# A change to a kernel

A Trainium2 kernel in raw Bass. Each change is traced through the code before it is run; then its result is given, and at the end why.

## The inputs

From the reference program:

~~~python
D_MODEL = 1024
BATCH = 1
SEQ = 256
DEPTH = 1
N_META = 16
EPS = 1e-6
D_HY = 512
HY_GROUPS = 8
HY_SHORT = 3
HY_EMB = 33
HY_BANDS = (HY_EMB - 1) // 2
HY_FFN = 64
HY_TARGET = 1e-2
HY_DECAY_HI = 0.3
HY_DECAY_LO = 1.5
D_RG = 1024
RG_HEADS = 8
RG_HEAD_DIM = D_RG // RG_HEADS
RG_CONV = 4
RG_C = 8.0
PEER_HEADS = 8
N_KEYS = 128
N_EXPERTS = N_KEYS * N_KEYS
D_KEY = 256
D_HALF = D_KEY // 2
PEER_TOPK = 16
PEER_CHUNK = 16
D_IN = 3 * D_HY + 2 * D_RG + 2 * D_MODEL
DEPTH_2 = 2
N_A = DEPTH_2 // 2
N_B = DEPTH_2 - N_A
HEAD_DIM = 64
CHUNK = 128
N_SG = 12
SG_WIDTH = N_SG * HEAD_DIM
DIL_PAIRS = ((128, 1), (512, 4), (2048, 16))
HEADS_PER_DIL = 4
N_DIL_HEADS = HEADS_PER_DIL * len(DIL_PAIRS)
DIL_Q_WIDTH = N_DIL_HEADS * HEAD_DIM
DIL_OUT_WIDTH = HEADS_PER_DIL * HEAD_DIM
N_MEM = 256
MEM_HEADS = 4
MEM_WIDTH = MEM_HEADS * HEAD_DIM
N_EXPERTS_2 = 16
N_EXPERT_GROUPS = 4
EXPERTS_PER_GROUP = N_EXPERTS_2 // N_EXPERT_GROUPS
TOP_K = 2
D_EXPERT = 1024
MOE_BLOCK = 128
def setup_inputs(seed=0):
    out = dict(first_inputs(seed))
    for name, value in second_inputs(seed + 1).items():
        if name != "x":
            out[name + "_2"] = value
    return out
def setup_inputs(seed=0):
    import zlib
    import numpy as np
    out = dict(_drawn_inputs(seed))
    spreads = {}
    factors = {'rg_gate_b': 4.338, 'sg_ln_g_2': 8.0, 'sg_ln_b_2': 8.0, 'hy_freq': 2.734}
    for name, (base, spread) in spreads.items():
        noise = np.random.default_rng([zlib.crc32(name.encode()), seed]).standard_normal(out[name].shape)
        drawn = base * np.exp(spread * noise) if base else spread * noise
        out[name] = __import__('jax').numpy.asarray(drawn.astype(out[name].dtype))
    for name, factor in factors.items():
        out[name] = (out[name] * factor).astype(out[name].dtype)
    return out
~~~

## The kernel

This version passes the check below. Parts that the changes do not touch are left out, as marked.

~~~python
import math
from contextlib import ExitStack
import numpy as np
import concourse.bass as bass
from concourse import mybir
F32 = mybir.dt.float32
U32 = mybir.dt.uint32
ALU = mybir.AluOpType
ACT = mybir.ActivationFunctionType
X_AXIS = mybir.AxisListType.X
P = 128
D = 1024
DC = D // P
T = 256
TT = T // P
# ... lines 16 to 47 left out
NE = 16
# ... lines 49 to 51 left out
LN_EPS = 1e-5
# ... lines 53 to 65 left out
class Room:
    def __init__(self, total, at=0):
        self.total, self.at = total, at
    def take(self, n):
        o = self.at
        self.at += n
        assert self.at <= self.total, (self.at, self.total)
        return o
class Count:
    def __init__(self, sem):
        self.sem, self.n = sem, 0
# ... lines 77 to 85 left out
def keep_busy(pe, bank, ident, n):
    for _ in range(n):
        pe.matmul(bank[:, 0:P], ident, ident, start=True, stop=True)
# ... lines 89 to 91 left out
class MemoryHeads:
    def __init__(self, K, sem, tile, xt, qt, sb, pt, stats, out, turn_banks, query_bank, score_banks, p_banks, value_bank):
        cut = K.cut
        self.K, self.tile, self.out = K, tile, out
        self.turn_banks, self.query_bank, self.score_banks = turn_banks, query_bank, score_banks
        self.p_banks, self.value_bank = p_banks, value_bank
        self.XT = cut(xt, P, DC, P)
        self.QT = cut(qt, P, MEM_PAIRS, P)
        self.SB = cut(sb, P, 2, MEM_PAIRS, T)
        self.PT = cut(pt, P, 2, MEM_PAIRS * 2, P)
        self.NEGM, self.LSUM, self.RL = (cut(stats + n * MEM_H, P, MEM_PAIRS, 2) for n in range(3))
        self.LSUM_ALL, self.RL_ALL = (cut(stats + n * MEM_H, P, MEM_H) for n in (1, 2))
        self.s_mm = sem("heads_x_turned_queries_scores_p_turned_values")
        self.s_act = sem("heads_xT_qT_exps_pT")
        self.s_vec = sem("heads_max_out")
    def tensor_turn(self, pe):
        K, t = self.K, self.tile
        for n in range(2):
            for c in range(4):
                m = pe.transpose(K.bank[self.turn_banks[n]][:, c * P:(c + 1) * P], K.h_res[:, t, (4 * n + c) * P:(4 * n + c + 1) * P], K.ident)
            m.then_inc(self.s_mm, 1)
# ... lines 113 to 118 left out
        K = self.K
# ... lines 120 to 131 left out
        K = self.K
# ... lines 133 to 140 left out
        K = self.K
# ... lines 142 to 147 left out
    def scalar_exps(self, act, a):
        for j in range(2):
            act.wait_ge(self.s_vec, H_MAX + j + 1)
            for p in range(MEM_PAIRS):
                a.activation(self.SB[:, j, p, :], self.SB[:, j, p, :], ACT.Exp, bias=self.NEGM[:, p, j:j + 1],
                             accum_out=self.LSUM[:, p, j:j + 1]).then_inc(self.s_act, 1)
    def tensor_p_turned(self, te, pe):
        K = self.K
# ... lines 156 to 168 left out
        K = self.K
# ... lines 170 to 184 left out
def front_stage(K):
    nc, cut, bank, sem, d, ident, H = K.nc, K.cut, K.bank, K.sem, K.dram, K.ident, K.h_res
    v, a, pe = nc.vector, nc.scalar, nc.tensor
    R = TOPK
# ... lines 189 to 195 left out
    at = Room(K.cols)
# ... lines 197 to 206 left out
    SM = cut(at.take(290), P, 290)
# ... lines 208 to 235 left out
    YHY = cut(hc + HT * L, P, HT, T)
# ... lines 237 to 251 left out
    SS, RSTD = SM[:, 280:283], SM[:, 284:287]
# ... lines 253 to 262 left out
    XT = [cut(base, P, DC, P) for base in (gatew + 2 * D, tail + 2 * DC * T)]
# ... lines 264 to 281 left out
    EXPS = cut(scan + DC * D + 4 * R, P, 4, R)
# ... lines 283 to 292 left out
    IOTA = cut(at.take(R), P, R)
# ... lines 294 to 296 left out
    PSS, PMS, PROOT, NEG, FSS = few[:, 0:4], few[:, 4:6], few[:, 6:8], few[:, 8:9], few[:, 10:12]
    WARM = few[:, 12:13]
# ... lines 299 to 322 left out
    MEMORY = [(layer, kind, i) for layer in range(2) for kind in range(2) for i in range(2)]
# ... lines 324 to 352 left out
    s_sq, s_root, s_nT, s_turn = sem("mix_squares"), sem("mix_root"), sem("mix_nT"), sem("mix_turned")
    s_ms, s_xn = sem("mix_meansq"), sem("mix_xn")
    s_sq1, s_rstd, s_xnm, s_nTa = (sem("mix_" + n) for n in ("squares_by_vector", "rstd", "xn_meta", "nT_by_scalar"))
    s_mm, s_ev = sem("mix_proj_mm"), sem("mix_proj")
# ... lines 357 to 364 left out
    s_hom, s_hg, s_rom, s_mg, s_wm, s_res = (sem("mix_" + n) for n in (
# ... lines 366 to 369 left out
    s_psq, s_pms, s_proot, s_xf, s_tr, s_xt = (sem("peer_" + n) for n in ("squares", "meansq", "root", "xn", "turned", "xT"))
# ... lines 371 to 377 left out
    K.s_win_q, K.s_a0 = K.lasting_sem("att0_win_q_in"), K.lasting_sem("att0_tile0_gate_mm")
    s_win_a = sem("att0_win_a_in")
    K.s_win = {n: K.lasting_sem(f"att0_win_{n}_in") for n in "bc"}
# ... lines 381 to 383 left out
    with nc.Block() as block:
# ... lines 385 to 476 left out
        def _(act):
# ... lines 478 to 492 left out
            def tile_out(n):
# ... lines 494 to 500 left out
                else:
                    t, m = divmod(n - T_G2, LATE_TILES)
                    a.activation(G2[:, m, t * P:(t + 1) * P], bank[n % 2][:, 0:P], ACT.Sigmoid,
                                 bias=col("pbias", T_G2 + m)).then_inc(s_ev, 1)
# ... lines 505 to 586 left out
            def root(t):
                for n in range(2):
                    act.wait_ge(s_res, 2 * t + n + 1)
                    a.activation(JUNK[t][:, n, :], H[:, t, n * 512:(n + 1) * 512], ACT.Square,
                                 accum_out=PSS[:, 2 * t + n:2 * t + n + 1]).then_inc(s_psq, 1)
# ... lines 592 to 608 left out
            def memory_out(j):
                layer, kind, i = MEMORY[j]
# ... lines 611 to 618 left out
            def final_squares(t):
                act.wait_ge(s_s, NQ)
                act.wait_ge(s_kvm, NM_JOBS)
                for n in range(2):
                    act.wait_ge(s_h, 2 * t + n + 1)
                    a.activation(PROD[:, n * 512:(n + 1) * 512], H[:, t, n * 512:(n + 1) * 512], ACT.Square,
                                 accum_out=PSS[:, 2 * t + n:2 * t + n + 1]).then_inc(s_psq, 1)
# ... lines 626 to 690 left out
        def _(te):
# ... lines 692 to 851 left out
            def memory(j):
                layer, kind, i = MEMORY[j]
# ... lines 854 to 950 left out
        def _(ve):
            ch = Count(K.s_dve)
            ch.n = K.dve_n
            def do(ins):
                ch.by(ins, ve)
# ... lines 956 to 963 left out
            v.tensor_scalar(SS, SS, 1.0 / D, EPS, ALU.mult, ALU.add).then_inc(s_ms, 1)
            ve.wait_ge(s_root, 1)
            v.reciprocal(RSTD, RSTD).then_inc(s_rstd, 1)
            ve.wait_ge(s_rstd, 1)
            for m in range(2):
                v.tensor_scalar(XN[:, m, :], H[:, m, :], RSTD[:, m:m + 1], None, ALU.mult).then_inc(s_xn, 1)
# ... lines 970 to 1111 left out
            for t in range(HT):
# ... lines 1113 to 1115 left out
                low, high = YHY[:, t, 0:n_low], YHY[:, t, n_low:]
# ... lines 1117 to 1132 left out
            def residual(t):
                for n in range(2):
                    ve.wait_ge(s_wm, 2 * t + n + 1)
                    o = H[:, t, n * 512:(n + 1) * 512]
                    v.tensor_tensor(o, o, bank[WO_BANKS[t][n]][:, :], ALU.add).then_inc(s_res, 1)
                ve.wait_ge(s_psq, 2 * t + 2)
                do(v.tensor_tensor(PMS[:, t:t + 1], PSS[:, 2 * t:2 * t + 1], PSS[:, 2 * t + 1:2 * t + 2], ALU.add))
                v.tensor_scalar(PMS[:, t:t + 1], PMS[:, t:t + 1], 1.0 / D, EPS, ALU.mult, ALU.add).then_inc(s_pms, 1)
                ve.wait_ge(s_proot, t + 1)
                do(v.reciprocal(PROOT[:, t:t + 1], PROOT[:, t:t + 1]))
                ve.wait_ge(s_gain, 16)
                v.scalar_tensor_tensor(XF[t], H[:, t, :], PROOT[:, t:t + 1], GF, ALU.mult, ALU.mult).then_inc(s_xf, 1)
# ... lines 1145 to 1161 left out
            both = [P, 2, R, R]
# ... lines 1163 to 1203 left out
            def final_norm(t):
# ... lines 1205 to 1207 left out
                v.scalar_tensor_tensor(H[:, t, :], H[:, t, :], FSS[:, t:t + 1], GL, ALU.mult, ALU.mult).then_inc(s_xf, 1)
# ... lines 1209 to 1268 left out
WIN_Q = KV_COLS
MIX_AT = WIN_Q + DC * MEM_W
MIX_MEM = [MIX_AT + t * (SG_W + MEM_W) + SG_W for t in range(TT)]
# ... lines 1272 to 1285 stand in the diff
        self.GRP, self.BR = (cut(at.take(NE), P, NE) for _ in range(2))
        self.SUMW, self.GWB = (cut(at.take(2 * NE), P, 2 * NE) for _ in range(2))
        self.LGT = cut(at.take(TT * NE), P, TT, NE)
        self.s_in, self.s_cst = sem("router_in"), sem("router_constants")
        self.s_mm, self.s_vec, self.s_xt = sem("router_products"), sem("router_weights_sums_logits_choice"), sem("router_xT_exp")
    def gpsimd_loads(self, pool):
        d = self.K.dram
        pool.dma_start(self.WR, d["w_router"].rearrange("p (c n) -> p c n", c=DC)).then_inc(self.s_in, 16)
        pool.dma_start(self.LNT, d["ln1_cols"][self.layer]).then_inc(self.s_in, 16)
        pool.dma_start(self.BR, d["b_router"].partition_broadcast(P)).then_inc(self.s_in, 16)
# ... lines 1296 to 1303 left out
    def vector_weights(self, ve, do, v):
        full = [P, DC, NE]
        ve.wait_ge(self.s_in, 48)
        do(v.tensor_tensor(self.GWR, self.WR, self.LNT[:, 0, :].unsqueeze(2).to_broadcast(full), ALU.mult))
        do(v.tensor_tensor(self.BWR, self.WR, self.LNT[:, 1, :].unsqueeze(2).to_broadcast(full), ALU.mult))
        do(v.tensor_reduce(self.SUMW[:, 0:NE], self.GWR.rearrange("p c e -> p e c"), X_AXIS, ALU.add))
        v.tensor_reduce(self.SUMW[:, NE:], self.BWR.rearrange("p c e -> p e c"), X_AXIS, ALU.add).then_inc(self.s_vec, 1)
    def tensor_weights(self, te, pe, bank):
        te.wait_ge(self.s_cst, 4)
        te.wait_ge(self.s_vec, WEIGHTS_SUMMED)
        pe.matmul(bank[:, 0:2 * NE], self.ONES, self.SUMW, start=True, stop=True).then_inc(self.s_mm, 1)
# ... lines 1315 to 1338 stand in the diff
        pe.matmul(ranks[:, NE:2 * NE], self.TRI, MSK[:, 1, :], start=True, stop=False)
        pe.matmul(ranks[:, NE:2 * NE], self.ONES, MSK[:, 0, :], start=False, stop=True)
        pe.matmul(ranks[:, 2 * NE:3 * NE], self.ONES, MSK[:, 0, :], start=True, stop=False)
# ... lines 1342 to 1379 stand in the diff
        do(v.tensor_tensor(PAIR[:, :, 3:5], sel[:, :, 0:2], sel[:, :, 2:4], ALU.add))
        do(v.tensor_tensor(PAIR[:, :, 5:6], sel[:, :, 0:1], sel[:, :, 3:4], ALU.add))
        do(v.tensor_reduce(GS8[:, :, 0:NGRP], PAIR.rearrange("p (t g) k -> p t g k", t=TT), X_AXIS, ALU.max))
# ... lines 1383 to 1386 left out
        do(v.tensor_tensor(OH, both(self.GRP), wide(K.GRPF), ALU.not_equal))
        do(v.scalar_tensor_tensor(SEL, OH, -BIG, SEL, ALU.mult, ALU.add))
        for t in range(TT):
            do(v.max(M8[:, t, :], SEL[:, t, :]))
            do(v.max_index(E8[:, t, :], M8[:, t, :], SEL[:, t, :]))
# ... lines 1392 to 1395 left out
        v.tensor_tensor(MSK, TMPA, TMPB, ALU.add).then_inc(self.s_vec, 1)
        ve.wait_ge(self.s_vec, CHOSEN)
    def vector_ranks(self, ve, do, v):
        K = self.K
        ve.wait_ge(self.s_mm, RANKS_MM)
        do(v.scalar_tensor_tensor(K.TMPA, K.bank[7][:, 0:TT * NE].rearrange("p (t e) -> p t e", t=TT), 1.0, K.MSK, ALU.add, ALU.mult))
        do(v.tensor_scalar(K.RK[:, :, 0:NE], K.TMPA, 1.0, None, ALU.subtract))
def gating_stage(K):
    nc, cut, bank, d, ident, H = K.nc, K.cut, K.bank, K.dram, K.ident, K.h_res
# ... lines 1405 to 1411 left out
    OUT = ((4, 5), (0, 1))
# ... lines 1413 to 1415 left out
    low = Room(moe_base(K, MOE_SLOTS), WIN_Q)
    LG = cut(low.take(D), P, D)
    LB = cut(low.take(D), P, D)
    assert low.at == MIX_AT
    MIX = cut(low.take(TT * CW), P, TT, CW)
    SCR = cut(low.take(D), P, D)
    SGO = cut(low.take(SG_W), P, SG_W)
    stats_at = low.take(128)
    stats = cut(stats_at, P, 128)
    MEAN, SS, RSTD = (stats[:, 32 + 4 * n:34 + 4 * n] for n in range(3))
    PART = stats[:, 66:70]
    GMEAN, GSS, GRSTD = (stats[:, 48 + 4 * n:50 + 4 * n] for n in range(3))
    WARM = stats[:, 64:65]
    SGB = stats[:, 72:72 + N_SG]
# ... lines 1430 to 1436 stand in the diff
    sb, qt = at.take(MEM_H * T), at.take(MEM_PAIRS * P)
    heads = MemoryHeads(K, lambda name: sem("tile1_" + name), 1, XT_1, qt, sb, pt, stats_at, cut(MIX_MEM[1], P, MEM_W),
                        (4, 5), 7, (4, 5), (6, 7), 2)
    XT = [cut(XT_0, P, DC, P), heads.XT]
    SGW = cut(at.take(N_SG * P), P, N_SG, P)
    at = Room(moe_base(K, 6), moe_base(K, 7))
    UG = cut(at.take(TT * 2 * SG_W), P, TT, 2 * SG_W)
    SGG = cut(at.take(SG_W), P, SG_W)
    at = Room(moe_base(K, 7), moe_base(K, 9))
    WO = cut(at.take(CC * D), P, CC, D)
    CENT = MIX
    GV = UG[:, :, SG_W:]
    CENTG = MIX[:, :, 0:SG_W]
    K.s_moe_w = [K.lasting_sem(f"moe0_w{i}_in") for i in range(MOE_SLOTS)]
# ... lines 1451 to 1459 left out
    s_mix, s_mt, s_mixt, s_om = sem("mix"), sem("mix_turned"), sem("mixT"), sem("out_mm")
    s_res, s_mean, s_sq, s_var, s_root = (sem(n) for n in ("residual", "mean", "squares", "variance", "root"))
    s_zero = sem("zero")
    with nc.Block() as block:
        @block.sync
        def _(sp):
# ... lines 1466 to 1472 left out
            sp.wait_ge(heads.s_mm, HQ_MM)
            sp.dma_start(LG, d["ln1_g"][0].partition_broadcast(P)).then_inc(s_par, 16)
            sp.dma_start(LB, d["ln1_b"][0].partition_broadcast(P)).then_inc(s_par, 16)
# ... lines 1476 to 1482 left out
            experts(0, 1, 2, 3)
            sp.wait_ge(s_mix, len(GATED))
# ... lines 1485 to 1491 stand in the diff
            router.gpsimd_loads(pool)
            K.clear_stale(pool)
            router.gpsimd(pool, nc.gpsimd, K.IOTA)
# ... lines 1495 to 1498 left out
        def _(act):
# ... lines 1500 to 1507 left out
            def gate_squares(t):
                act.wait_ge(s_gmean, t + 1)
                a.activation(SCR[:, 0:SG_W], GV[:, t, :], ACT.Square, bias=GMEAN[:, t:t + 1],
                             accum_out=GSS[:, t:t + 1]).then_inc(s_gsq, 1)
# ... lines 1512 to 1522 left out
            a.activation(GRSTD, GSS, ACT.Sqrt).then_inc(s_groot, 1)
# ... lines 1524 to 1531 left out
            for n in range(1, 4):
                mix_turned(n)
# ... lines 1534 to 1548 stand in the diff
            def project(kind, i):
                n = job(kind, i)
                if n >= 3:
# ... lines 1552 to 1554 left out
                for c in range(DC):
                    m = pe.matmul(bank[JOB_BANKS[n]][:, :], XT[i][:, c, :], WIN[kind][:, c, :], start=(c == 0), stop=(c == DC - 1))
                m.then_inc(s_pm, 1)
            def mix_turn(n):
                te.wait_ge(*((s_mix, n) if n else (heads.s_vec, H_OUT)))
# ... lines 1560 to 1566 left out
            def out_part(t, n, part):
                for c in MIX_ORDER[part]:
                    m = pe.matmul(bank[OUT[t][n]][:, :], MIXT[:, c, t * P:(t + 1) * P], WO[:, c, n * 512:(n + 1) * 512],
                                  start=(c == MIX_ORDER[0][0]), stop=(c == MIX_ORDER[3][-1]))
                if part == 3:
                    m.then_inc(s_om, 1)
# ... lines 1573 to 1577 left out
            te.wait_ge(router.s_vec, SUMS_READ)
# ... lines 1579 to 1584 left out
            te.wait_ge(heads.s_vec, H_OUT)
# ... lines 1586 to 1595 left out
            for n in range(2):
                out_part(0, n, 0)
            te.wait_ge(s_mixt, 2)
            for n in range(2):
                out_part(0, n, 1)
            mix_turn(2)
            te.wait_ge(s_pj, len(JOBS))
            out_part(1, 0, 0)
            out_part(1, 0, 1)
            mix_turn(3)
            out_part(1, 1, 0)
            out_part(1, 1, 1)
            te.wait_ge(s_mixt, 4)
            for t in range(TT):
# ... lines 1610 to 1616 stand in the diff
            ch.n = K.dve_n
            def do(ins):
                ch.by(ins, ve)
            v.memset(stats[:, 0:72], 0.0).then_inc(s_zero, 1)
            ve.wait_ge(s_zero, 1)
            v.memset(WARM, 1.0).then_inc(s_zero, 1)
            router.vector_weights(ve, do, v)
            ve.wait_ge(heads.s_mm, HX_TURNED + 2)
            for t in range(TT):
                do(v.tensor_scalar(H[:, t, :], H[:, t, :], ALPHA, None, ALU.mult))
            heads.vector_scores(ve, do, v)
            router.vector_sums(ve, v, bank[7])
# ... lines 1629 to 1639 left out
            v.tensor_scalar(GSS, GSS, 1.0 / SG_W, LN_EPS, ALU.mult, ALU.add).then_inc(s_gvar, 1)
# ... lines 1641 to 1659 left out
            gated(0, 2)
            ve.wait_ge(s_pj, len(JOBS))
            gated(1, 0)
# ... lines 1663 to 1688 stand in the diff
    return [K.cut(moe_base(K, slots), P, DC, w) for slots, w in ((8, N_DH * HD), (2, N_DH * HD), (4, N_DH * HD + MEM_W))]
def next_turned(K):
    return K.cut(moe_base(K, 8) + DC * N_DH * HD, P, DC, T)
def dilated_stage(K):
    nc, cut, bank, d, ident, H = K.nc, K.cut, K.bank, K.dram, K.ident, K.h_res
# ... lines 1694 to 1704 left out
    OUT = ((2, 3), (0, 1))
    MIX_CHUNKS, MIX_BANKS = ((2, 3), (0, 1)), (0, 4)
    MKT, MV = K.MKT[1], K.MV[1]
    at = Room(moe_base(K, 4), moe_base(K, 6))
# ... lines 1709 to 1711 left out
    at = Room(moe_base(K, 8), moe_base(K, 9))
    WO = cut(at.take(CC * D), P, CC, D)
    XT = next_turned(K)
    WV, WK, WIN = dilated_weights(K)
    at = Room(moe_base(K, 9), moe_base(K, 10))
    vv = at.take(TT * N_DH * HD)
    VV = cut(vv, P, TT, N_DH * HD)
    oall = at.take(DC * T)
    MIXT = [cut(at.take(2 * T), P, 2, T), cut(vv, P, 2, T)]
    OALL = cut(oall, P, TT, N_DH, HD)
    at = Room(moe_base(K, MOE_SLOTS), ROUTE_COLS + 2 * T + 2 * MEM_W)
# ... lines 1723 to 1725 left out
    PB, CENT = cut(pb, P, 2, TT * T), cut(pb, P, TT, D)
    PT = cut(at.take(2 * 4 * P), P, 2, 4, P)
    MIX = cut(at.take(TT * CW), P, TT, CW)
    LG = cut(at.take(D), P, D)
    LB = cut(at.take(D), P, D)
    stats = cut(at.take(400), P, 400)
# ... lines 1732 to 1738 stand in the diff
    ORDER = [0, 1, 2, 3, DPAIRS, DPAIRS + 1, 4, 5]
    for p in ORDER:
        JOBS += [("k", p)] if p < DPAIRS else []
# ... lines 1742 to 1754 left out
    s_mix, s_mt, s_mixt, s_om = sem("mix"), sem("mix_turned"), sem("mixT"), sem("out_mm")
    s_res, s_mean, s_sq, s_var, s_root = (sem(n) for n in ("residual", "mean", "squares", "variance", "root"))
# ... lines 1757 to 1762 left out
    with nc.Block() as block:
        @block.sync
        def _(sp):
# ... lines 1766 to 1770 left out
            sp.dma_start(LB, d["ln1_b"][1].partition_broadcast(P)).then_inc(s_par, 16)
# ... lines 1772 to 1779 left out
            experts(2, 3, 6)
            sp.wait_ge(s_sm, HEADS)
            sp.wait_ge(s_sc, HEADS)
# ... lines 1783 to 1789 stand in the diff
            router.gpsimd_loads(pool)
            K.clear_stale(pool)
            router.gpsimd(pool, nc.gpsimd, K.IOTA)
        @block.scalar
        def _(act):
# ... lines 1795 to 1804 left out
            def exps(p):
                for h in (2 * p, 2 * p + 1):
# ... lines 1807 to 1809 left out
                    for t in range(TT):
                        ks = keys_of(h, t)
                        act.wait_ge(s_sb, TT * n + t + 1)
                        a.activation(PB[:, h % 2, ks], SB[:, h % 2, ks], ACT.Exp, bias=NEGM[:, t, h:h + 1],
                                     accum_out=LSUM[:, t, h:h + 1]).then_inc(s_ex, 1)
# ... lines 1815 to 1837 left out
            a.activation(lex, lex, ACT.Exp).then_inc(s_le, 1)
            turned(ORDER[-1])
            act.wait_ge(s_zero, 2)
# ... lines 1841 to 1855 stand in the diff
                n = job(kind, i)
                b = bank[n % 2]
                if n >= 2:
# ... lines 1859 to 1866 left out
                for c in range(DC):
                    if kind == "v":
                        to, left, right = b[:, 0:VW], XT[:, c, i // 2 * P:(i // 2 + 1) * P], WV[:, c, i % 2 * VW:(i % 2 + 1) * VW]
# ... lines 1870 to 1893 left out
            def values(p):
                if p == ORDER[0]:
                    te.wait_ge(s_pj, VALUE_JOBS)
                    te.wait_ge(router.s_vec, SUMS_READ)
# ... lines 1898 to 1914 left out
            def out_part(t, n, part):
                for c in MIX_CHUNKS[part]:
                    m = pe.matmul(bank[OUT[t][n]][:, :], MIXT[part][:, c % 2, t * P:(t + 1) * P], WO[:, c, n * 512:(n + 1) * 512],
                                  start=(part == 0 and c == MIX_CHUNKS[0][0]), stop=(part == 1 and c == MIX_CHUNKS[1][-1]))
                if part:
                    m.then_inc(s_om, 1)
# ... lines 1921 to 1941 left out
            out_part(1, 0, 0)
            out_part(1, 1, 0)
            turn(ORDER[-1])
            te.wait_ge(s_sc, HEADS)
            out_part(0, 0, 0)
            values(ORDER[-1])
            out_part(0, 1, 0)
# ... lines 1949 to 1958 stand in the diff
            ch.n = K.dve_n
            def do(ins):
                ch.by(ins, ve)
            def highest(p):
                for h in (2 * p, 2 * p + 1):
# ... lines 1964 to 1974 left out
                    for t in range(TT):
                        v.tensor_reduce(NEGM[:, t, h:h + 1], SB[:, h % 2, keys_of(h, t)], X_AXIS, ALU.max, negate=True).then_inc(s_sb, 1)
# ... lines 1977 to 1980 left out
            v.memset(SS, 0.0).then_inc(s_zero, 1)
            v.memset(WARM, 1.0).then_inc(s_zero, 1)
# ... lines 1983 to 2035 left out
                else:
                    m.then_inc(s_mix, 1)
# ... lines 2038 to 2063 stand in the diff
MOE_SLOTS = 10
PASSES = 2 * T // P
HALVES = 2 * len(MOE_STEPS)
# ... lines 2067 to 2070 left out
def moe_load(K, sp, layer, i, pair):
    name, h = MOE_STEPS[i // 2]
    src = K.dram[name][layer * NE + pair * 2 + h:layer * NE + pair * 2 + h + 1, :, i % 2, :]
    return sp.dma_start(moe_slot(K, (pair * HALVES + i) % MOE_SLOTS), src.rearrange("o p (c j n) -> p (o c) j n", j=2, n=512))
def moe_stage(K, layer):
    nc, cut, bank, d, ident, H = K.nc, K.cut, K.bank, K.dram, K.ident, K.h_res
    v, a, pe = nc.vector, nc.scalar, nc.tensor
    last_layer = layer == 1
    def sem(name):
        return K.sem(f"moe{layer}_{name}")
# ... lines 2081 to 2086 left out
    at = Room(moe_base(K, AHEAD), ROUTE_COLS + 2 * T + 2 * MEM_W)
    RING = [moe_slot(K, i) for i in range(AHEAD)]
    XE = cut(at.take(DC * P), P, DC, P)
    SG = cut(at.take(D), P, D)
    HS = cut(at.take(D), P, D)
# ... lines 2092 to 2097 left out
    LB, LG = XE.rearrange("p c n -> p (c n)"), HS
    CENT = H
    stats = cut(at.take(12), P, 12)
    MEAN, SS, RSTD = (stats[:, 2 * n:2 * n + 2] for n in range(3))
    PART, WARM = stats[:, 6:10], stats[:, 10:11]
    XT = next_turned(K)
    IOTA, RK, GT, TMPA, TMPB, RS = K.IOTA, K.RK, K.GT, K.TMPA, K.TMPB, K.RS
# ... lines 2105 to 2113 left out
    s_zero, s_mean, s_sq, s_var, s_root = (sem(n) for n in ("statistics_zero", "mean", "squares", "variance", "root"))
    s_xt = sem("next_x_turned")
    if not last_layer:
        K.s_att_w = [K.lasting_sem(f"att1_{n}_weights_in") for n in ("value", "key", "query")]
# ... lines 2118 to 2141 left out
    with nc.Block() as block:
        @block.sync
        def _(sp):
            def load(q, e):
                for i in range(AHEAD if isinstance(q, int) and e == 0 else 0, HALVES):
# ... lines 2147 to 2149 left out
                    moe_load(K, sp, layer, i, e).then_inc(s_w[s % AHEAD], 16)
            visits(sp, load)
            more = sp.value_load(K.NMORE[0:1, 0:1], min_val=0, max_val=PASSES - 1)
            def norm_params():
                sp.wait_ge(s_step, more * (PAIRS * HALVES) + (PAIRS * HALVES - 4))
                sp.dma_start(LB, d["ln2_b"][layer].partition_broadcast(P)).then_inc(s_par, 16)
                sp.wait_ge(s_htm, more * (PAIRS * 2) + PAIRS * 2)
                sp.dma_start(LG, d["ln2_g"][layer].partition_broadcast(P)).then_inc(s_par, 16)
# ... lines 2158 to 2168 left out
            if last_layer:
                for t in range(TT):
                    sp.wait_ge(s_fin, t + 1)
                    sp.dma_start(K.out[t * P:(t + 1) * P, :], H[:, t, :]).then_inc(s_out, 16)
# ... lines 2173 to 2177 left out
        def _(act):
# ... lines 2179 to 2203 left out
            for t in range(TT):
                act.wait_ge(s_mean, t + 1)
                if t:
                    act.wait_ge(s_sq, t)
                a.activation(SG, Y[:, t, :], ACT.Square, bias=MEAN[:, t:t + 1], accum_out=SS[:, t:t + 1]).then_inc(s_sq, 1)
            for t in range(TT):
                act.wait_ge(s_var, t + 1)
                a.activation(RSTD[:, t:t + 1], SS[:, t:t + 1], ACT.Sqrt).then_inc(s_root, 1)
            if not last_layer:
                for t in range(TT):
                    for n in range(2 - t):
                        act.wait_ge(s_xt, 2 * t + n + 1)
# ... lines 2216 to 2218 left out
        def _(te):
# ... lines 2220 to 2242 left out
            def visit(q, e):
# ... lines 2244 to 2262 left out
                pe.transpose(bank[6][:, 0:P], PG[:, 0, :], ident)
                pe.transpose(bank[6][:, P:T], PG[:, 1, :], ident).then_inc(s_pgm, 1)
                te.wait_ge(s_xe, n * 2 + (2 if last else 4))
                for h in range(2):
                    step(q, e, 4 + h, HT, 4 + h)
            def finish(n):
                te.wait_ge(s_ye, n * 2 + 2)
# ... lines 2270 to 2276 stand in the diff
                    te.wait_ge(s_fin, t + 1)
                    for c in range(DC):
                        x = pe.transpose(bank[4 + 2 * t + c // 4][:, c % 4 * P:(c % 4 + 1) * P], H[:, t, c * P:(c + 1) * P], ident)
                        if c % 4 == 3:
                            x.then_inc(s_xt, 1)
        @block.vector
        def _(ve):
            ch = Count(K.s_dve)
            ch.n = K.dve_n
            def do(ins):
                ch.by(ins, ve)
            full = [P, TT, NE]
# ... lines 2289 to 2300 left out
            def after_first():
                for t in range(TT):
                    v.tensor_scalar(Y[:, t, :], H[:, t, :], ALPHA, None, ALU.mult).then_inc(s_acc, 1)
# ... lines 2304 to 2348 left out
            for t in range(TT):
# ... lines 2350 to 2355 left out
                v.tensor_scalar(MEAN[:, t:t + 1], MEAN[:, t:t + 1], -1.0 / D, None, ALU.mult).then_inc(s_mean, 1)
            for t in range(TT):
                ve.wait_ge(s_mean, t + 1)
                do(v.scalar_tensor_tensor(CENT[:, t, :], Y[:, t, :], MEAN[:, t:t + 1], LG, ALU.add, ALU.mult))
                ve.wait_ge(s_sq, t + 1)
                v.tensor_scalar(SS[:, t:t + 1], SS[:, t:t + 1], 1.0 / D, LN_EPS, ALU.mult, ALU.add).then_inc(s_var, 1)
            for t in range(TT):
                ve.wait_ge(s_root, t + 1)
                do(v.reciprocal(RSTD[:, t:t + 1], RSTD[:, t:t + 1]))
                v.scalar_tensor_tensor(H[:, t, :], CENT[:, t, :], RSTD[:, t:t + 1], LB, ALU.mult, ALU.add).then_inc(s_fin, 1)
            if not last_layer:
                ve.wait_ge(s_xt, 2 * TT)
# ... lines 2368 to 2374 left out
def build(nc, dram, out):
    with ExitStack() as ctx:
        K = Kit()
        K.nc, K.dram, K.out = nc, dram, out
        K.lasting_sem = lambda name: ctx.enter_context(nc.semaphore(name))
        K.bank = [ctx.enter_context(nc.psum_tensor(f"bank{i}", [P, 512], F32)) for i in range(8)]
        K.h_res = ctx.enter_context(nc.sbuf_tensor("h_res", [P, TT, D], F32))
        K.ident = ctx.enter_context(nc.sbuf_tensor("ident", [P, P], F32))[:, :]
        K.cols = 50900
        arena = ctx.enter_context(nc.sbuf_tensor("arena", [P, K.cols], F32))
        def cut(at, p, *shape):
            n = math.prod(shape)
            ap = arena[0:p, at:at + n]
            names = "abcd"[:len(shape)]
            if len(shape) == 1:
                return ap
            return ap.rearrange(f"p ({' '.join(names)}) -> p {' '.join(names)}", **dict(zip(names, shape)))
# ... lines 2392 to 2394 left out
        K.cut, K.clear_stale = cut, clear_stale
        route = Room(ROUTE_COLS)
        K.IOTA = cut(route.take(P), P, P)
        K.RK, K.GT = (cut(route.take(TT * PASSES * NE), P, TT, PASSES * NE) for _ in range(2))
        K.PRB, K.MSK, K.SEL, K.OH, K.TMPA, K.TMPB = (cut(route.take(TT * NE), P, TT, NE) for _ in range(6))
        K.PAIR = cut(route.take(8 * 6), P, 8, 6)
        K.GS8, K.M8, K.E8F, K.G8 = (cut(route.take(16), P, TT, 8) for _ in range(4))
        K.E8, K.GI8 = (cut(route.take(16), P, TT, 8).bitcast(U32) for _ in range(2))
        K.NM_, K.SUMS, K.RS, K.GRPF = (cut(route.take(2), P, 2) for _ in range(4))
        K.CNT, K.NPF = (cut(route.take(1), P, 1) for _ in range(2))
        K.NPASS, K.NSTEPS, K.NMORE = (cut(route.take(1), P, 1).bitcast(U32) for _ in range(3))
        kv = Room(KV_COLS, ROUTE_COLS)
        K.MKT, K.MV = [None] * 2, [None] * 2
        for layer in (1, 0):
            K.MKT[layer] = cut(kv.take(2 * T), P, 2, T)
            K.MV[layer] = cut(kv.take(2 * MEM_W), P, 2, MEM_W)
        K.WIN_Q = cut(WIN_Q, P, DC, MEM_W)
        K.s_ident = K.lasting_sem("identity_then_iota")
        K.s_dve = K.lasting_sem("dve_chain")
        K.dve_n = 0
        K.stale = []
# ... lines 2416 to 2468 left out
def kernel(**inputs):
# ... lines 2470 to 2524 left out
    dram = {k[3:]: nc.dram_tensor(k, x.shape, _mybir.dt.from_np(x.dtype), kind="ExternalInput").ap() for k, x in arrays.items()}
# ... lines 2526 to 2529 left out
~~~

## The check

Each version is built for the chip and then run in the instruction-level simulator with its race detector on. The run must end, and the outputs must be finite and agree with the reference within bounds. A version can fail by a data race, a semaphore race, a deadlock, NaN or inf, wrong values, a read of memory that it has not written, or a refusal by the build. The simulator fills memory that was never written with NaN and refuses most reads of bytes that still belong to an earlier tile. The race detector takes semaphore waits and drains, with what follows from them, as order. Queue order serves between TensorE's matmuls and transposes, except in the row-tile case below; on another engine it does not order a compute instruction's write after an earlier compute instruction's read, whatever the distance. It also counts as data races, when nothing orders them, two engines on one PSUM bank and 32-partition quadrant, reads included; two matmuls from different row tiles of one tiling mode into one bank and quadrant; and two Pool instructions in which different Q7 cores both read or both write the same 16 partitions, the cores being counted from each operand's start partition. A wait on an engine's compute instruction covers its earlier compute instructions. Most reads of SBUF or PSUM bytes last written under another tensor's name are refused, padding included.

## Change 1, to the kernel above

~~~diff
--- before.py
+++ after.py
@@ -1272,14 +1272,15 @@
 WIN_A, XT_0, WIN_B, WIN_C, XT_1 = 36480, 40576, 41600, 45696, 49792
 assert XT_0 == WIN_A + DC * 512 and WIN_B == XT_0 + DC * P and WIN_C == WIN_B + DC * 512 and XT_1 == WIN_C + DC * 512
 A0_BANK = 3
-SUMS_MM, TURNED_MM, LOGITS_MM, RANKS_MM = 1, 1, 1 + 2 * TT, 1 + 2 * TT + TT + 1
-WEIGHTS_SUMMED, SUMS_READ, LOGITS_READ, CHOSEN = 1, 2, 3, 4
-XT_DONE = 2 * TT
+SUMS_MM, TURNED_MM, LOGITS_MM = 1, (1, 4), (4, 7)
+RANKS_MM = LOGITS_MM[-1] + 1
+WEIGHTS_SUMMED, SUMS_READ, LOGITS_READ, CHOSEN = 1, 2, (3, 4), 5
+TURNED_OUT, EXPS = (0, 3), (3, 6)
 class Router:
-    def __init__(self, K, sem, at, layer, turn_banks, logit_bank, idle_bank, x_turned):
+    def __init__(self, K, sem, at, layer, turn_banks, logit_banks, idle_bank, x_turned):
         cut = K.cut
         self.K, self.layer = K, layer
-        self.turn_banks, self.logit_bank, self.idle_bank, self.XT = turn_banks, logit_bank, idle_bank, x_turned
+        self.turn_banks, self.logit_banks, self.idle_bank, self.XT = turn_banks, logit_banks, idle_bank, x_turned
         self.WR, self.GWR, self.BWR = (cut(at.take(DC * NE), P, DC, NE) for _ in range(3))
         self.LNT = cut(at.take(2 * DC), P, 2, DC)
         self.TRI, self.ONES = (cut(at.take(P), P, P) for _ in range(2))
@@ -1315,24 +1316,25 @@
     def vector_sums(self, ve, v, bank):
         ve.wait_ge(self.s_mm, SUMS_MM)
         v.tensor_copy(self.GWB, bank[:, 0:2 * NE]).then_inc(self.s_vec, 1)
-    def tensor(self, te, pe, s_res):
+    def tensor_turn(self, te, pe, s_res, t):
         K = self.K
-        for t in range(TT):
-            te.wait_ge(s_res, 2 * t + 2)
-            for n in range(2):
-                for c in range(4):
-                    m = pe.transpose(K.bank[self.turn_banks[2 * t + n]][:, c * P:(c + 1) * P],
-                                     K.h_res[:, t, (4 * n + c) * P:(4 * n + c + 1) * P], K.ident)
-                m.then_inc(self.s_mm, 1)
+        for n in range(2):
+            te.wait_ge(s_res, 2 * t + n + 1)
+            for c in range(4):
+                m = pe.transpose(K.bank[self.turn_banks[2 * t + n]][:, c * P:(c + 1) * P],
+                                 K.h_res[:, t, (4 * n + c) * P:(4 * n + c + 1) * P], K.ident)
+            m.then_inc(self.s_mm, 1)
+    def tensor_logits(self, te, pe, t):
         te.wait_ge(self.s_vec, SUMS_READ)
-        for t in range(TT):
-            for c in range(DC):
-                if c % 4 == 0:
-                    te.wait_ge(self.s_xt, 2 * t + c // 4 + 1)
-                m = pe.matmul(K.bank[self.logit_bank][:, t * NE:(t + 1) * NE], self.XT[:, c, t * P:(t + 1) * P], self.GWR[:, c, :],
-                              start=(c == 0), stop=(c == DC - 1))
-            m.then_inc(self.s_mm, 1)
-        keep_busy(pe, K.bank[self.idle_bank], K.ident, 36)
+        for c in range(DC):
+            if c % 4 == 0:
+                te.wait_ge(self.s_xt, TURNED_OUT[t] + c // 4 + 1)
+            m = pe.matmul(self.K.bank[self.logit_banks[t]][:, 0:NE], self.XT[:, c, t * P:(t + 1) * P], self.GWR[:, c, :],
+                          start=(c == 0), stop=(c == DC - 1))
+        m.then_inc(self.s_mm, 1)
+    def tensor_ranks(self, te, pe):
+        K = self.K
+        keep_busy(pe, K.bank[self.idle_bank], K.ident, 14)
         te.wait_ge(self.s_vec, CHOSEN)
         ranks, MSK = K.bank[7], K.MSK
         pe.matmul(ranks[:, 0:NE], self.TRI, MSK[:, 0, :], start=True, stop=True)
@@ -1342,38 +1344,36 @@
         pe.matmul(ranks[:, 2 * NE:3 * NE], self.ONES, MSK[:, 1, :], start=False, stop=True).then_inc(self.s_mm, 1)
     def scalar_turned(self, act, a, t):
         for n in range(2):
-            act.wait_ge(self.s_mm, TURNED_MM + 2 * t + n + 1)
+            act.wait_ge(self.s_mm, TURNED_MM[t] + n + 1)
             a.activation(self.XT[:, 4 * n:4 * n + 4, t * P:(t + 1) * P],
                          self.K.bank[self.turn_banks[2 * t + n]][:, :].rearrange("p (a b) -> p a b", a=4),
                          ACT.Copy).then_inc(self.s_xt, 1)
-    def scalar_exps(self, act, a):
+    def scalar_exps(self, act, a, t):
         K = self.K
-        act.wait_ge(self.s_vec, LOGITS_READ)
-        for t in range(TT):
-            a.activation(K.PRB[:, t, :], self.LGT[:, t, :], ACT.Exp, bias=K.NM_[:, t:t + 1],
-                         accum_out=K.SUMS[:, t:t + 1]).then_inc(self.s_xt, 1)
-    def vector_logits(self, ve, do, v, mean, rstd):
+        act.wait_ge(self.s_vec, LOGITS_READ[t])
+        a.activation(K.PRB[:, t, :], self.LGT[:, t, :], ACT.Exp, bias=K.NM_[:, t:t + 1],
+                     accum_out=K.SUMS[:, t:t + 1]).then_inc(self.s_xt, 1)
+    def vector_logits(self, ve, do, v, mean, rstd, t):
         K = self.K
-        ve.wait_ge(self.s_mm, LOGITS_MM + TT)
+        ve.wait_ge(self.s_mm, LOGITS_MM[t])
         ve.wait_ge(self.s_vec, SUMS_READ)
-        for t in range(TT):
-            do(v.scalar_tensor_tensor(self.LGT[:, t, :], self.GWB[:, 0:NE], mean[:, t:t + 1],
-                                      K.bank[self.logit_bank][:, t * NE:(t + 1) * NE], ALU.mult, ALU.add))
-        for t in range(TT):
-            do(v.scalar_tensor_tensor(self.LGT[:, t, :], self.LGT[:, t, :], rstd[:, t:t + 1], self.GWB[:, NE:], ALU.mult, ALU.add))
-        v.tensor_reduce(K.NM_, self.LGT, X_AXIS, ALU.max, negate=True).then_inc(self.s_vec, 1)
+        do(v.scalar_tensor_tensor(self.LGT[:, t, :], self.GWB[:, 0:NE], mean[:, t:t + 1],
+                                  K.bank[self.logit_banks[t]][:, 0:NE], ALU.mult, ALU.add))
+        do(v.scalar_tensor_tensor(self.LGT[:, t, :], self.LGT[:, t, :], rstd[:, t:t + 1], self.GWB[:, NE:], ALU.mult, ALU.add))
+        v.tensor_reduce(K.NM_[:, t:t + 1], self.LGT[:, t, :], X_AXIS, ALU.max, negate=True).then_inc(self.s_vec, 1)
+    def vector_weighed(self, ve, do, v, t):
+        K = self.K
+        ve.wait_ge(self.s_xt, EXPS[t])
+        do(v.reciprocal(K.RS[:, t:t + 1], K.SUMS[:, t:t + 1]))
+        do(v.scalar_tensor_tensor(K.SEL[:, t, :], K.PRB[:, t, :], K.RS[:, t:t + 1], self.BR, ALU.mult, ALU.add))
     def vector_choose(self, ve, do, v):
         K = self.K
-        PRB, SEL, OH, TMPA, TMPB, MSK = K.PRB, K.SEL, K.OH, K.TMPA, K.TMPB, K.MSK
+        SEL, OH, TMPA, TMPB, MSK = K.SEL, K.OH, K.TMPA, K.TMPB, K.MSK
         full = [P, TT, NE]
         def wide(x):
             return x.unsqueeze(2).to_broadcast(full)
         def both(x):
             return x.unsqueeze(1).to_broadcast(full)
-        ve.wait_ge(self.s_xt, XT_DONE + TT)
-        do(v.reciprocal(K.RS, K.SUMS))
-        do(v.tensor_tensor(PRB, PRB, wide(K.RS), ALU.mult))
-        do(v.tensor_tensor(SEL, PRB, both(self.BR), ALU.add))
         sel = SEL.rearrange("p t (g k) -> p (t g) k", g=NGRP)
         PAIR, GS8, G8, GI8, M8, E8 = K.PAIR, K.GS8, K.G8, K.GI8, K.M8, K.E8
         do(v.tensor_tensor(PAIR[:, :, 0:3], sel[:, :, 0:3], sel[:, :, 1:4], ALU.add))
@@ -1430,7 +1430,7 @@
     at = Room(moe_base(K, 9), moe_base(K, 10))
     pt = at.take(CC * T)
     MIXT = cut(pt, P, CC, T)
-    router = Router(K, sem, low, 0, (2, 3, 6, 7), 4, 0, cut(at.take(DC * T), P, DC, T))
+    router = Router(K, sem, low, 0, (2, 3, 6, 7), (4, 5), 0, cut(at.take(DC * T), P, DC, T))
     assert moe_base(K, 4) <= WIN_A and XT_1 + DC * P <= K.cols
     WIN = {"a": cut(WIN_A, P, DC, 512), "b": cut(WIN_B, P, DC, 512), "c": cut(WIN_C, P, DC, 512)}
     at = Room(moe_base(K, 5), moe_base(K, 6))
@@ -1485,7 +1485,7 @@
             experts(6)
             sp.wait_ge(s_om, 4)
             experts(7, 8)
-            sp.wait_ge(router.s_mm, LOGITS_MM + TT)
+            sp.wait_ge(router.s_mm, LOGITS_MM[-1])
             experts(9)
         @block.gpsimd
         def _(pool):
@@ -1534,15 +1534,18 @@
             act.wait_ge(s_zero, 2)
             a.activation(WARM, WARM, ACT.Sqrt)
             for t in range(TT):
+                if t:
+                    act.wait_ge(router.s_xt, EXPS[t - 1])
+                    a.activation(WARM, WARM, ACT.Sqrt)
                 router.scalar_turned(act, a, t)
                 act.wait_ge(s_mean, t + 1)
                 if t:
                     act.wait_ge(s_sq, t)
                 a.activation(SCR, H[:, t, :], ACT.Square, bias=MEAN[:, t:t + 1], accum_out=SS[:, t:t + 1]).then_inc(s_sq, 1)
-            act.wait_ge(s_var, 1)
-            a.activation(RSTD, SS, ACT.Sqrt).then_inc(s_root, 1)
-            a.activation(WARM, WARM, ACT.Exp)
-            router.scalar_exps(act, a)
+                act.wait_ge(s_var, t + 1)
+                a.activation(RSTD[:, t:t + 1], SS[:, t:t + 1], ACT.Sqrt).then_inc(s_root, 1)
+                a.activation(WARM, WARM, ACT.Exp)
+                router.scalar_exps(act, a, t)
         @block.tensor
         def _(te):
             heads.tensor_turn(pe)
@@ -1610,7 +1613,13 @@
                 for n in range(2):
                     for part in (2, 3):
                         out_part(t, n, part)
-            router.tensor(te, pe, s_res)
+                        if (t, n, part) == (1, 0, 2):
+                            router.tensor_turn(te, pe, s_res, 0)
+                        if (t, n, part) == (1, 0, 3):
+                            router.tensor_logits(te, pe, 0)
+            router.tensor_turn(te, pe, s_res, 1)
+            router.tensor_logits(te, pe, 1)
+            router.tensor_ranks(te, pe)
         @block.vector
         def _(ve):
             ch = Count(K.s_dve)
@@ -1663,26 +1672,43 @@
             gated(2, 1)
             ve.wait_ge(s_par, 32)
             do(v.memset(K.GS8, -BIG))
-            for t in range(TT):
-                for n in range(2):
-                    ve.wait_ge(s_om, 2 * t + n + 1)
-                    o = H[:, t, n * 512:(n + 1) * 512]
-                    v.tensor_tensor_reduce(o, o, bank[OUT[t][n]][:, :], 1.0, 0.0, ALU.add, ALU.add,
-                                           PART[:, 2 * t + n:2 * t + n + 1]).then_inc(s_res, 1)
+            def residual(t, n):
+                ve.wait_ge(s_om, 2 * t + n + 1)
+                o = H[:, t, n * 512:(n + 1) * 512]
+                v.tensor_tensor_reduce(o, o, bank[OUT[t][n]][:, :], 1.0, 0.0, ALU.add, ALU.add,
+                                       PART[:, 2 * t + n:2 * t + n + 1]).then_inc(s_res, 1)
+            def mean(t):
                 ve.wait_ge(s_res, 2 * t + 2)
                 do(v.tensor_tensor(MEAN[:, t:t + 1], PART[:, 2 * t:2 * t + 1], PART[:, 2 * t + 1:2 * t + 2], ALU.add))
                 v.tensor_scalar(MEAN[:, t:t + 1], MEAN[:, t:t + 1], -1.0 / D, None, ALU.mult).then_inc(s_mean, 1)
-            ve.wait_ge(s_mean, TT)
-            for t in range(TT):
+                ve.wait_ge(s_mean, t + 1)
+            def centred(t):
                 do(v.scalar_tensor_tensor(CENT[:, t, :], H[:, t, :], MEAN[:, t:t + 1], LG, ALU.add, ALU.mult))
-            ve.wait_ge(s_sq, TT)
-            v.tensor_scalar(SS, SS, 1.0 / D, LN_EPS, ALU.mult, ALU.add).then_inc(s_var, 1)
-            ve.wait_ge(s_root, 1)
-            do(v.reciprocal(RSTD, RSTD))
-            router.vector_logits(ve, do, v, MEAN, RSTD)
-            do(v.scalar_tensor_tensor(H[:, 0, :], CENT[:, 0, :], RSTD[:, 0:1], LB, ALU.mult, ALU.add))
+            def deviation(t):
+                ve.wait_ge(s_sq, t + 1)
+                v.tensor_scalar(SS[:, t:t + 1], SS[:, t:t + 1], 1.0 / D, LN_EPS, ALU.mult, ALU.add).then_inc(s_var, 1)
+                ve.wait_ge(s_root, t + 1)
+                do(v.reciprocal(RSTD[:, t:t + 1], RSTD[:, t:t + 1]))
+            def normed(t):
+                do(v.scalar_tensor_tensor(H[:, t, :], CENT[:, t, :], RSTD[:, t:t + 1], LB, ALU.mult, ALU.add))
+            for n in range(2):
+                residual(0, n)
+            mean(0)
+            residual(1, 0)
+            centred(0)
+            deviation(0)
+            ve.wait_ge(router.s_mm, TURNED_MM[0] + 2)
+            normed(0)
+            router.vector_logits(ve, do, v, MEAN, RSTD, 0)
+            residual(1, 1)
+            mean(1)
+            router.vector_weighed(ve, do, v, 0)
+            centred(1)
+            deviation(1)
+            router.vector_logits(ve, do, v, MEAN, RSTD, 1)
+            router.vector_weighed(ve, do, v, 1)
             router.vector_choose(ve, do, v)
-            do(v.scalar_tensor_tensor(H[:, 1, :], CENT[:, 1, :], RSTD[:, 1:2], LB, ALU.mult, ALU.add))
+            normed(1)
             router.vector_ranks(ve, do, v)
             K.dve_n = ch.n
 def dilated_weights(K):
@@ -1732,7 +1758,7 @@
     NEGM, LSUM, RL = (stats[:, 64 * n:64 * n + TT * HEADS].rearrange("p (t h) -> p t h", t=TT) for n in range(3))
     MEAN, SS, RSTD, WARM = stats[:, 200:202], stats[:, 202:204], stats[:, 204:206], stats[:, 206:207]
     PART = stats[:, 208:212]
-    router = Router(K, sem, at, 1, (4, 5, 6, 7), 0, 2, cut(oall, P, DC, T))
+    router = Router(K, sem, at, 1, (4, 5, 6, 7), (2, 3), 0, cut(oall, P, DC, T))
     low, lex, lsm = (stats[:, 224 + 24 * n:248 + 24 * n] for n in range(3))
     K.s_moe_w = [K.lasting_sem(f"moe1_w{i}_in") for i in range(MOE_SLOTS)]
     JOBS = [("v", 0), ("v", 2), ("v", 1), ("v", 3)]
@@ -1783,7 +1809,7 @@
             experts(4, 5)
             sp.wait_ge(s_om, 4)
             experts(8)
-            sp.wait_ge(router.s_mm, LOGITS_MM + TT)
+            sp.wait_ge(router.s_mm, LOGITS_MM[-1])
             experts(9)
         @block.gpsimd
         def _(pool):
@@ -1841,15 +1867,18 @@
             a.activation(WARM, WARM, ACT.Sqrt)
             mix_turned(1)
             for t in range(TT):
+                if t:
+                    act.wait_ge(router.s_xt, EXPS[t - 1])
+                    a.activation(WARM, WARM, ACT.Sqrt)
                 router.scalar_turned(act, a, t)
                 act.wait_ge(s_mean, t + 1)
                 if t:
                     act.wait_ge(s_sq, t)
                 a.activation(SCR, H[:, t, :], ACT.Square, bias=MEAN[:, t:t + 1], accum_out=SS[:, t:t + 1]).then_inc(s_sq, 1)
-            act.wait_ge(s_var, 1)
-            a.activation(RSTD, SS, ACT.Sqrt).then_inc(s_root, 1)
-            a.activation(WARM, WARM, ACT.Exp)
-            router.scalar_exps(act, a)
+                act.wait_ge(s_var, t + 1)
+                a.activation(RSTD[:, t:t + 1], SS[:, t:t + 1], ACT.Sqrt).then_inc(s_root, 1)
+                a.activation(WARM, WARM, ACT.Exp)
+                router.scalar_exps(act, a, t)
         @block.tensor
         def _(te):
             def project(kind, i):
@@ -1949,10 +1978,15 @@
             te.wait_ge(s_pt, HEADS)
             mix_turn(1)
             te.wait_ge(s_mixt, 2)
-            for t in range(TT):
-                for n in range(2):
-                    out_part(t, n, 1)
-            router.tensor(te, pe, s_res)
+            for n in range(2):
+                out_part(0, n, 1)
+            out_part(1, 0, 1)
+            router.tensor_turn(te, pe, s_res, 0)
+            out_part(1, 1, 1)
+            router.tensor_logits(te, pe, 0)
+            router.tensor_turn(te, pe, s_res, 1)
+            router.tensor_logits(te, pe, 1)
+            router.tensor_ranks(te, pe)
         @block.vector
         def _(ve):
             ch = Count(K.s_dve)
@@ -2038,26 +2072,43 @@
             ve.wait_ge(s_pj, len(JOBS))
             ve.wait_ge(s_par, 32)
             do(v.memset(K.GS8, -BIG))
-            for t in range(TT):
-                for n in range(2):
-                    ve.wait_ge(s_om, 2 * t + n + 1)
-                    o = H[:, t, n * 512:(n + 1) * 512]
-                    v.tensor_tensor_reduce(o, o, bank[OUT[t][n]][:, :], 1.0, 0.0, ALU.add, ALU.add,
-                                           PART[:, 2 * t + n:2 * t + n + 1]).then_inc(s_res, 1)
+            def residual(t, n):
+                ve.wait_ge(s_om, 2 * t + n + 1)
+                o = H[:, t, n * 512:(n + 1) * 512]
+                v.tensor_tensor_reduce(o, o, bank[OUT[t][n]][:, :], 1.0, 0.0, ALU.add, ALU.add,
+                                       PART[:, 2 * t + n:2 * t + n + 1]).then_inc(s_res, 1)
+            def mean(t):
                 ve.wait_ge(s_res, 2 * t + 2)
                 do(v.tensor_tensor(MEAN[:, t:t + 1], PART[:, 2 * t:2 * t + 1], PART[:, 2 * t + 1:2 * t + 2], ALU.add))
                 v.tensor_scalar(MEAN[:, t:t + 1], MEAN[:, t:t + 1], -1.0 / D, None, ALU.mult).then_inc(s_mean, 1)
-            ve.wait_ge(s_mean, TT)
-            for t in range(TT):
+                ve.wait_ge(s_mean, t + 1)
+            def centred(t):
                 do(v.scalar_tensor_tensor(CENT[:, t, :], H[:, t, :], MEAN[:, t:t + 1], LG, ALU.add, ALU.mult))
-            ve.wait_ge(s_sq, TT)
-            v.tensor_scalar(SS, SS, 1.0 / D, LN_EPS, ALU.mult, ALU.add).then_inc(s_var, 1)
-            ve.wait_ge(s_root, 1)
-            do(v.reciprocal(RSTD, RSTD))
-            router.vector_logits(ve, do, v, MEAN, RSTD)
-            do(v.scalar_tensor_tensor(H[:, 0, :], CENT[:, 0, :], RSTD[:, 0:1], LB, ALU.mult, ALU.add))
+            def deviation(t):
+                ve.wait_ge(s_sq, t + 1)
+                v.tensor_scalar(SS[:, t:t + 1], SS[:, t:t + 1], 1.0 / D, LN_EPS, ALU.mult, ALU.add).then_inc(s_var, 1)
+                ve.wait_ge(s_root, t + 1)
+                do(v.reciprocal(RSTD[:, t:t + 1], RSTD[:, t:t + 1]))
+            def normed(t):
+                do(v.scalar_tensor_tensor(H[:, t, :], CENT[:, t, :], RSTD[:, t:t + 1], LB, ALU.mult, ALU.add))
+            for n in range(2):
+                residual(0, n)
+            mean(0)
+            residual(1, 0)
+            centred(0)
+            deviation(0)
+            ve.wait_ge(router.s_mm, TURNED_MM[0] + 2)
+            normed(0)
+            router.vector_logits(ve, do, v, MEAN, RSTD, 0)
+            residual(1, 1)
+            mean(1)
+            router.vector_weighed(ve, do, v, 0)
+            centred(1)
+            deviation(1)
+            router.vector_logits(ve, do, v, MEAN, RSTD, 1)
+            router.vector_weighed(ve, do, v, 1)
             router.vector_choose(ve, do, v)
-            do(v.scalar_tensor_tensor(H[:, 1, :], CENT[:, 1, :], RSTD[:, 1:2], LB, ALU.mult, ALU.add))
+            normed(1)
             router.vector_ranks(ve, do, v)
             K.dve_n = ch.n
 MOE_STEPS = (("w_gate", 0), ("w_gate", 1), ("w_up", 0), ("w_up", 1), ("w_down", 0), ("w_down", 1))
@@ -2270,7 +2321,7 @@
                 te.wait_ge(s_pgt, n + 1)
                 te.wait_ge(s_acc, n * 4 + TT)
                 add_back(n)
-            keep_busy(pe, bank[0], ident, 8)
+            keep_busy(pe, bank[0], ident, 4)
             visits(te, visit, lambda m: pack(m, m * 2), finish)
             if not last_layer:
                 for t in range(TT):
~~~

### Trace

1. Hunks in order.
 - Constants: `TURNED_MM`, `LOGITS_MM`, `LOGITS_READ`, `EXPS` and `TURNED_OUT` become per tile. `XT_DONE` goes.
 - `Router` takes two `logit_banks`; its PE part splits into turn, logits and ranks, with 14 idle matmuls instead of 36.
 - The scalar router methods, `vector_logits` and `vector_weighed` take `t`. `vector_weighed` forms `SEL` from `PRB*RS+BR`, and `PRB` is no longer normalised in place.
 - Gating: logit banks (4, 5), idle 0. `experts(9)` waits on `LOGITS_MM[-1]`; scalar, tensor and vector orders are interleaved by tile.
 - Dilated: the same, with logit banks (2, 3) and idle 0.
 - MoE: `keep_busy` 8 becomes 4.

2. Do the counts agree? `s_mm`: weights 1, turn 0 gives 2 and 3, logits 0 gives 4, turn 1 gives 5 and 6, logits 1 gives 7, ranks 8. The scalar waits are `TURNED_MM[t] + n + 1` = 2, 3 and 5, 6; `LOGITS_MM` = (4, 7); `RANKS_MM` = 8. `s_xt`: copies 1, 2, exp 3, copies 4, 5, exp 6, against `TURNED_OUT` = (0, 3) and `EXPS` = (3, 6). `s_vec`: 1, 2, then 3 and 4 from the two `NM_` reductions, then 5 from `MSK`. All match, and the printed increments of each of these semaphores come from one engine.

3. Does the gating order deadlock? PE issues out(0,0), out(0,1), giving `s_om` 2, then out(1,0,2), then turn 0 waiting `s_res` 1 and 2. Vector reaches those from `residual(0, n)` alone. PE then does out(1,0,3), `s_om` 3, and logits 0 waits `s_xt` 2, which follows `s_mm` 3.
 Vector: `mean(0)`, `residual(1, 0)` on `s_om` 3, `centred(0)`, then `deviation(0)` on `s_sq` 1. Scalar has done its copies and waits only `s_mean` 1, so the square runs; `s_var` 1 and `s_root` 1 follow. Scalar then waits `s_vec` 3, which vector sets after `s_mm` 4. Logits 0 needs nothing further from vector.

4. Second tile: `residual(1, 1)` waits `s_om` 4, issued after logits 0. `mean(1)` gives `s_mean` 2, and `vector_weighed` 0 waits `s_xt` 3, set by exp 0. Turn 1 waits `s_res` 3 and 4; scalar copies at `s_mm` 5 and 6, squares on `s_mean` 2, and `deviation(1)` proceeds. Logits 1 gives 7, exp 1 gives `s_xt` 6, choose gives 5, ranks 8. No cycle.

5. Dilated order: out(0,0), out(0,1) and out(1,0) set `s_om` 3 before turn 0; out(1,1) sets 4 before logits 0. After `mean(0)` vector needs `s_om` 3 before it feeds anything more, so this is looser than step 3 and also acyclic.

6. PSUM, gating. Logits 0 in bank 4: its last reader, `residual(0, 0)`, is covered by the PE wait on `s_res` 1. Logits 1 in bank 5: covered by `s_res` 2. Vector reads bank 4 after `s_mm` 4, while later PE work goes to banks 1, 6, 7, 5, 0. Does the idle loop in bank 0 meet `residual(1, 0)`? PE has waited `s_res` 3 in turn 1, so no. Scalar reads bank 2 while PE is on 3 or 0, bank 3 while PE is on 0 or 4, and banks 6 and 7 before logits 1 completes. Ranks in bank 7 wait `CHOSEN`, which follows `s_mm` 7 and so the copies through `s_xt` 5. `start=(c == 0)` clears bits only in the bank of its own group; the Trainium skill's PSUM page confines the zero region to that bank, so the open out(1,0) group in bank 0 survives the transposes in banks 2 and 3.

7. PSUM, dilated. Turn 0 uses banks 4 and 5; `MIX_BANKS` includes 4, and `te.wait_ge(s_mixt, 2)` precedes. Logits in 2 and 3 follow `s_res` 1 and 2; idle bank 0 follows `s_res` 3. No pair of engines overlaps in a bank.

8. Does `normed(0)` overwrite `H[:, 0, :]` too early? PE's transposes are covered by `ve.wait_ge(router.s_mm, TURNED_MM[0] + 2)` = 3. Scalar's square is covered by `s_sq` 1 in `deviation(0)`, and vector's own read by the `do` on `centred`. For tile 1, `s_mm` 7 and `s_sq` 2 precede `normed(1)`. Closed.

9. `CENT` in gating is `MIX`. `centred(0)` now follows `s_om` 3 rather than 4. PE's mix transposes all precede out(1,0,3), and a wait on an engine's compute instruction covers its earlier compute instructions. In dilated `CENT` overlays `PB`; the printed PE work on out part 1 comes after the head work in the same way. Lines 1723 to 1725 that place the buffer are left out.

10. Same-engine hazards on scalar. `WARM` is sqrt, exp, sqrt, exp in place. Exp 0 follows the wait on `s_var` 1, which follows `s_sq` 1 and so the first sqrt. The second sqrt follows `act.wait_ge(router.s_xt, EXPS[t - 1])`, covering exp 0 on `PRB` and the earlier warm exp. The second exp follows `s_var` 2. `SCR` is reused only after `s_sq` 1. Closed.

11. Vector hazards and column sharing: `SS`, `RSTD`, `MEAN`, `NM_`, `SUMS`, `RS` are split by column, so scalar's `SS[:, 1:2]` write is disjoint from vector's `SS[:, 0:1]`. `mean` waits its own `s_mean`; `LGT` and `RSTD` steps go through `do`. `SUMS[:, t]` is read after `EXPS[t]`. The operands are [P, 1] scalars with [P, 16] tensors and one PSUM input at most, which is legal.

12. Prefetch: `XT` in gating and dilated sits in slot 9, whose load waits `s_mm` 7, after the last logits matmul read it. Slots 7 and 8 still wait `s_om` 4. MoE's shorter idle loop alters no count.

13. Does unnormalised `PRB` change values? `SEL` keeps the normalised probability plus bias, so the choice is the same. The gates come from moe lines left out (2304 to 2348). `moe_stage` takes `RS` in hand, which suits a renormalisation over the chosen experts and would cancel a per-token factor, but those lines decide and are not printed.

14. Nothing printed fails. The riskiest new access is `normed(0)` over `H[:, 0, :]` while PE and scalar still use that tile; the waits on `s_mm` 3 and `s_sq` 1 close it. The residual doubt is whether the gates are renormalised; should they not be, values would be wrong. The forecast is a pass.

Verdict before the run: it passes the check (chance of passing: 86 in 100).

### Result

The version passed the check.

## Why change 1 passed

A near version failed with a data race:

~~~text
RaceCondition: Single-core race (core 0)
READ(arena) without proper synchronization with prior op WRITE(arena) which is Activation instruction #596, but this READ is only synchronized with Activation instructions through #595.
Prior Instruction I-7446 : ACT Activation out=[dt.float32@arena_set+8800:[[50900, 128], [1, 1]]] in=[dt.float32@arena_set+8800:[[50900, 128], [1, 1]], 0, 1, 0] func=ActivationFunctionType.Exp 
Current Instruction I-7449 : ACT Activation out=[dt.float32@arena_set+8800:[[50900, 128], [1, 1]]] in=[dt.float32@arena_set+8800:[[50900, 128], [1, 1]], 0, 1, 0] func=ActivationFunctionType.Sqrt 
~~~

From that version to this one:

~~~diff
--- before.py
+++ after.py
@@ -1536,4 +1536,5 @@
             for t in range(TT):
                 if t:
+                    act.wait_ge(router.s_xt, EXPS[t - 1])
                     a.activation(WARM, WARM, ACT.Sqrt)
                 router.scalar_turned(act, a, t)
@@ -1868,4 +1869,5 @@
             for t in range(TT):
                 if t:
+                    act.wait_ge(router.s_xt, EXPS[t - 1])
                     a.activation(WARM, WARM, ACT.Sqrt)
                 router.scalar_turned(act, a, t)
~~~

The place most easily broken is the one-column scratch `WARM` on the scalar engine. The tile loop now runs `a.activation(WARM, WARM, ACT.Exp)` at the end of trip 0 and `a.activation(WARM, WARM, ACT.Sqrt)` at the start of trip 1, so the second reads and writes what the first wrote.

`act.wait_ge(router.s_xt, EXPS[t - 1])` keeps it ordered. `EXPS[0]` is 3, and the third increment of `s_xt` comes from the `ACT.Exp` on `K.PRB`, which scalar issues after the `WARM` Exp. By the check's rule a wait on an engine's compute instruction covers its earlier compute instructions, so the `WARM` Exp is complete.

The near version lacks just these two waits. Its message names an `ACT.Exp` (I-7446) and an `ACT.Sqrt` (I-7449), each with in and out at `arena_set+8800`, synchronized "only" through Activation #595 while the write is #596. That matches the `WARM` pair; that 8800 is `WARM` is likely, since its base is not printed.

The deciding rule, from the message: issue order on the scalar engine does not order a read after an earlier write. The skill's PSUM page calls that queue strict FIFO, which is about order of issue and not stated as completion. The message does not say which of the two stages raced.

On a chip. No chip run of this version is shown, and a pass in the simulator leaves that open.

The trace in hindsight. Step 10 decided it: it quoted `act.wait_ge(router.s_xt, EXPS[t - 1])` and said it covers "the earlier warm exp", which is what the near version shows. Step 14 ranked another access riskiest, "The riskiest new access is `normed(0)`"; its waits do hold.

Step 12 is right that the router's `XT` sits in slot 9: in gating it is cut from the `at` that starts at `moe_base(K, 10)`, behind `MIXT`, and `low` gives only the router's other buffers. Its "Slots 7 and 8 still wait `s_om` 4" fits gating only; in dilated just `experts(8)` stands between that wait and the one for slot 9.

Steps 7 and 9 leaned on left-out lines for head work, and step 13 on left-out gate lines; the pass settles its value doubt in the simulator. The counts of step 2 recompute correctly.

To carry over. When a block is moved into a per-tile loop, check scratch that a later trip reuses on the same engine, TensorE aside, dummy warm-up activations included, for a wait on the earlier write or on a compute instruction issued after it, for an explicit drain, or for what follows from these through another engine's waits.
